# A change to a kernel

A Trainium2 kernel in raw Bass. Each change is traced through the code before it is run; then its result is given, and at the end why.

## The inputs

From the reference program:

~~~python
D_MODEL = 1024
BATCH = 1
SEQ = 256
DEPTH = 2
D_MIX = D_MODEL
D_ATTN = D_MIX // 2
D_CONV = D_MIX - D_ATTN
N_HEADS = 4
QK_NOPE = 128
QK_ROPE = 64
V_HEAD = D_ATTN // N_HEADS
Q_LORA = 256
KV_LORA = 128
CONV_WIDTH = 3
D_IN = Q_LORA + KV_LORA + QK_ROPE + 3 * D_CONV
ROPE_BASE = 10000.0
Q_BLOCK = 128
D_FF = 2816
N_EXPERTS = 8
TOP_K = 2
D_FF_EXPERT = 3584
N_DENSE = (DEPTH + 1) // 2
N_MOE = DEPTH // 2
RMS_EPS = 1e-6
LN_EPS = 1e-5
DEEPNORM_ALPHA = (2 * DEPTH) ** 0.25
DEEPNORM_BETA = (8 * DEPTH) ** -0.25
ADA_INIT_SCALE = 0.1
kernel_name = "hybrid_mla_shortconv_moe_deepnorm_adaln"
_drawn_inputs = setup_inputs
def setup_inputs(seed: int = 0) -> dict:
    key = jax.random.key(seed)
    ks = iter(jax.random.split(key, 32))
    nrm = lambda shape, std: jax.random.normal(next(ks), shape, jnp.float32) * std
    gain = lambda shape: 1.0 + nrm(shape, 0.01)
    L = DEPTH
    x = nrm((BATCH, SEQ, D_MODEL), 1.0)
    c = nrm((BATCH, D_MODEL), 1.0)
    positions = (jnp.arange(SEQ, dtype=jnp.int32)[None, :]
                 + jax.random.randint(next(ks), (BATCH, 1), 0, 1024, dtype=jnp.int32))
    b_ada = nrm((L, 6, D_MODEL), 0.01)
    b_ada = b_ada.at[:, 2].add(1.0).at[:, 5].add(1.0).reshape(L, 6 * D_MODEL)
    return {
        "x": x,
        "c": c,
        "positions": positions,
        "w_in": nrm((L, D_MODEL, D_IN), D_MODEL ** -0.5),
        "q_norm_g": gain((L, Q_LORA)),
        "kv_norm_g": gain((L, KV_LORA)),
        "w_uq": nrm((L, Q_LORA, N_HEADS * (QK_NOPE + QK_ROPE)), Q_LORA ** -0.5),
        "w_ukv": nrm((L, KV_LORA, N_HEADS * (QK_NOPE + V_HEAD)), KV_LORA ** -0.5),
        "conv_w": nrm((L, CONV_WIDTH, D_CONV), CONV_WIDTH ** -0.5),
        "mix_norm_g": gain((L, D_MIX)),
        "w_o": nrm((L, D_MIX, D_MODEL), D_MIX ** -0.5 * DEEPNORM_BETA),
        "w_ada": nrm((L, D_MODEL, 6 * D_MODEL), D_MODEL ** -0.5 * ADA_INIT_SCALE),
        "b_ada": b_ada,
        "ln1_g": gain((L, D_MODEL)),
        "ln1_b": nrm((L, D_MODEL), 0.01),
        "ln2_g": gain((L, D_MODEL)),
        "ln2_b": nrm((L, D_MODEL), 0.01),
        "ffn_w_gate": nrm((N_DENSE, D_MODEL, D_FF), D_MODEL ** -0.5),
        "ffn_w_up": nrm((N_DENSE, D_MODEL, D_FF), D_MODEL ** -0.5),
        "ffn_w_down": nrm((N_DENSE, D_FF, D_MODEL), D_FF ** -0.5 * DEEPNORM_BETA),
        "moe_router_w": nrm((N_MOE, D_MODEL, N_EXPERTS), D_MODEL ** -0.5),
        "moe_router_b": nrm((N_MOE, N_EXPERTS), 0.01),
        "moe_w_gate": nrm((N_MOE, N_EXPERTS, D_MODEL, D_FF_EXPERT), D_MODEL ** -0.5),
        "moe_w_up": nrm((N_MOE, N_EXPERTS, D_MODEL, D_FF_EXPERT), D_MODEL ** -0.5),
        "moe_w_down": nrm((N_MOE, N_EXPERTS, D_FF_EXPERT, D_MODEL), D_FF_EXPERT ** -0.5 * DEEPNORM_BETA),
    }
def setup_inputs(seed=0):
    import zlib
    import numpy as np
    out = dict(_drawn_inputs(seed))
    spreads = {}
    factors = {'q_norm_g': 6.894,
     'kv_norm_g': 8.0,
     'mix_norm_g': 8.0,
     'ln1_g': 2.713,
     'ln2_g': 3.415,
     'moe_router_b': 31.567,
     'ln2_b': 2.863}
    for name, (base, spread) in spreads.items():
        noise = np.random.default_rng([zlib.crc32(name.encode()), seed]).standard_normal(out[name].shape)
        drawn = base * np.exp(spread * noise) if base else spread * noise
        out[name] = __import__('jax').numpy.asarray(drawn.astype(out[name].dtype))
    for name, factor in factors.items():
        out[name] = (out[name] * factor).astype(out[name].dtype)
    return out
~~~

## The kernel

This version passes the check below. Parts that the changes do not touch are left out, as marked.

~~~python
from contextlib import ExitStack
import numpy as np
import concourse.bass as bass
from concourse import mybir
F32 = mybir.dt.float32
F32R = mybir.dt.float32r
I32 = mybir.dt.int32
ALU = mybir.AluOpType
ACT = mybir.ActivationFunctionType
AX_X = mybir.AxisListType.X
P = 128
D = 1024
KC = D // P
# ... lines 14 to 22 left out
FF = 2816
FF_STEPS = FF // 256
# ... lines 25 to 35 left out
RING = 7
SLOT = 4096
UNIT = 1024
SRING = 4
HEAD = 4
SCATTER_BANKS = ((5, 6), (7, 2))
GATE_BANKS = (0, 7)
FF_UNITS = 6 * FF_STEPS
E_UNITS = 12 * E_STEPS
E_LOADS = 3 * E_STEPS
SMALL = (("q_norm_g", Q_LORA // P), ("kv_norm_g", KV_LORA // P), ("mix_norm_g", KC), ("conv_w", 3 * CC),
         ("ln1_g", KC), ("ln1_b", KC), ("ln2_g", KC), ("ln2_b", KC))
PRM_AT = {name: KC + L * sum(rows for _, rows in SMALL[:n]) for n, (name, _) in enumerate(SMALL)}
PRM = KC + L * sum(rows for _, rows in SMALL)
PRM_LOADS = 1 + len(SMALL) + 1 + 1
# ... lines 51 to 61 stand in the diff
        scale = 2.0 ** (bits - 1 - np.floor(np.log2(abs(rest))))
        part = float(np.floor(rest * scale) / scale)
        parts.append(part)
        rest -= part
    parts.append(float(np.float32(rest)))
    return parts
def ff_first_unit(s):
    return 0 if s == 0 else 4 + 6 * (s - 1)
def moe_first_unit(j):
    return 0 if j == 0 else 8 + 12 * (j - 1)
def trunk(nc, a, out):
    with ExitStack() as ctx:
# ... lines 74 to 76 left out
        def sem(name):
            sems[name] = ctx.enter_context(nc.semaphore(name))
            return sems[name]
        ps = ctx.enter_context(nc.psum_tensor("ps", [P, 8, 512], F32))
        raw = sb("raw", [P, RING, SLOT])
# ... lines 82 to 93 left out
        before = sb("before", [P, P])
# ... lines 95 to 165 left out
        w_hi = sb("w_hi", [P, SRING, UNIT], F32R, ff)
        w_lo = sb("w_lo", [P, SRING, UNIT], F32R, ff)
        h_hi = sb("h_hi", [P, KC, T], F32R, ff)
        h_lo = sb("h_lo", [P, KC, T], F32R, ff)
        sil = sb("sil", [P, 512], stack=ff)
        hid_hi = sb("hid_hi", [P, 512], F32R, ff)
        hid_lo = sb("hid_lo", [P, 512], F32R, ff)
        hid = h_t[:, 4:8, P:T]
        sel = h_t[:, 0:2, P:T]
        sel_t = h_lo[:, 0:2, P:T]
        y_hi = (h_hi[:, 0:4, P:T], h_hi[:, 4:8, P:T])
        y_lo = (hid_hi, hid_lo)
        ff.close()
        moe_acc = yv
        xg_hi, xg_lo, xg = h_hi[:, :, 0:P], h_lo[:, :, 0:P], h_t[:, :, 0:P]
        slot_full = [sem(f"slot_full{k}") for k in range(RING)]
        ada_summed = sem("ada_summed")
        unit_hi, unit_lo, unit_used = sem("unit_hi"), sem("unit_lo"), sem("unit_used")
        prm_loaded, x_loaded, ln_loaded, rt_loaded = (sem("prm_loaded"), sem("x_loaded"), sem("ln_loaded"),
                                                      sem("rt_loaded"))
        const_order, consts = sem("const_order"), sem("consts")
        dve_order, act_order = sem("dve_order"), sem("act_order")
        bank7_full, bank7_free = sem("bank7_full"), sem("bank7_free")
        c_ready, angles, trig_ready = sem("c_ready"), sem("angles"), sem("trig_ready")
        xn_ready, gained, fold_ready = sem("xn_ready"), sem("gained"), sem("fold_ready")
        x_ready, xt_mm, ht_ready = sem("x_ready"), sem("xt_mm"), sem("ht_ready")
        ht2_ready, h_hi_ready, h_lo_ready = sem("ht2_ready"), sem("h_hi_ready"), sem("h_lo_ready")
        za_mm, zb_mm, zc_mm, zu_mm = sem("za_mm"), sem("zb_mm"), sem("zc_mm"), sem("zu_mm")
        gb_ready, gc_ready, cu_ready = sem("gb_ready"), sem("gc_ready"), sem("cu_ready")
# ... lines 195 to 214 left out
        xg_mm, xg_ready, xg_hi_ready, xg_lo_ready = (sem("xg_mm"), sem("xg_ready"), sem("xg_hi_ready"),
                                                     sem("xg_lo_ready"))
        y_ready, y_lo_ready, scatter_mm, acc_ready = (sem("y_ready"), sem("y_lo_ready"), sem("scatter_mm"),
                                                      sem("acc_ready"))
        xg2_ready, xg2_hi = sem("xg2_ready"), sem("xg2_hi")
        out_done = sem("out_done")
        def strip_src(l, n):
            return a["w_ada"][l][:, n * 512:(n + 1) * 512].rearrange("(c p) n -> p c n", p=P)
        def win_src(l, lo, hi):
            return a["w_in"][l][:, lo:hi].rearrange("(c p) n -> p c n", p=P)
# ... lines 225 to 231 stand in the diff
            load_ada(0, n)
        for l in range(L):
            z0 = ZA
# ... lines 235 to 250 stand in the diff
            load_pe(("oa", l), [(0, SLOT, 4, a["w_o"][l][0:512, :].rearrange("(c p) n -> p c n", p=P))],
                    (ya_mm, TT * (l + 1)))
            if l == 0:
                for s in range(FF_STEPS + 1):
                    if s < FF_STEPS:
                        cols = slice(s * 256, (s + 1) * 256)
                        loads.append((("gu", s), [
# ... lines 258 to 265 stand in the diff
                        loads.append((("dn", s - 1), [
                            (0, 2048, 2, a["ffn_w_down"][0][rows, :].rearrange("(c p) n -> p c n", p=P))],
                            (unit_lo, end)))
        place_of, full_at = {}, {}
        filled = [0] * RING
        for n, (name, parts, _) in enumerate(loads):
            filled[n % RING] += 16 * len(parts)
            place_of[name] = n % RING
            full_at[name] = filled[n % RING]
        L0 = len(loads)
        def slot_of(name):
            return raw[:, place_of[name], :]
        def wait_load(eng, name):
            eng.wait_ge(slot_full[place_of[name]], full_at[name])
        def moe_slot(m):
            return (L0 + m) % RING
        def moe_full(i, m):
            k = moe_slot(m)
            nth = sum(1 for q in range(m) if moe_slot(q) == k) + 1
            return i * (16 * (E_LOADS // RING)) + (filled[k] + 16 * nth)
        e_loads = []
        for j in range(E_STEPS + 1):
            if j < E_STEPS:
                e_loads += [("g", j), ("u", j)]
            if j >= 1:
                e_loads.append(("d", j - 1))
        def bank7(use):
            return BANK7.index(use)
# ... lines 294 to 298 left out
        def _(sp):
            sp.dma_start(prm_rows[0:KC, :], a["c"].rearrange("a (k p) -> (a k) p", p=P)).then_inc(prm_loaded, 16)
            for name, rows in SMALL:
                src = a[name].rearrange("l j (k p) -> (l j k) p" if name == "conv_w" else "l (k p) -> (l k) p", p=P)
                sp.dma_start(prm_rows[PRM_AT[name]:PRM_AT[name] + L * rows, :], src).then_inc(prm_loaded, 16)
            sp.dma_start(ada_bias[:, :, :], a["b_ada"].rearrange("l (k n) -> k l n", n=512)).then_inc(prm_loaded, 16)
            sp.dma_start(pos_i[:, :], a["positions"][0].rearrange("(t p) -> p t", p=P),
                          allow_slow_non_contiguous=True).then_inc(prm_loaded, 16)
            for n, (name, parts, _) in enumerate(loads):
                if n >= RING:
                    s, value = loads[n - RING][2]
                    sp.wait_ge(s, value)
                for lo, hi, chunks, src in parts:
                    dst = raw[:, n % RING, lo:hi].rearrange("p (c n) -> p c n", c=chunks)
                    sp.dma_start(dst, src).then_inc(slot_full[n % RING], 16)
                if name == ("ada", 0, 3):
                    for t in range(TT):
                        sp.dma_start(x_sb[:, t, :], a["x"][0, t * P:(t + 1) * P, :]).then_inc(x_loaded, 16)
            def expert_loads(i, e, first):
                for m, (kind, j) in enumerate(e_loads):
                    if first and m < RING:
                        s, value = loads[L0 + m - RING][2]
                        sp.wait_ge(s, value)
                    else:
                        sp.wait_ge(unit_lo, i * E_UNITS + (FF_UNITS + 4 * (m - RING + 1)))
                    if kind == "d":
                        src = a["moe_w_down"][0][bass.ds(e, 1), j * 512:(j + 1) * 512, :]
                        src = src.rearrange("a (c p) n -> p (a c) n", p=P)
                    else:
                        w = a["moe_w_gate"] if kind == "g" else a["moe_w_up"]
                        src = w[0][bass.ds(e, 1), :, j * 512:(j + 1) * 512].rearrange("a (c p) n -> p (a c) n", p=P)
                    k = moe_slot(m)
                    dst = raw[:, k, :].rearrange("p (c n) -> p c n", c=4 if kind == "d" else KC)
                    sp.dma_start(dst, src).then_inc(slot_full[k], 16)
            expert_loads(0, 0, True)
            with sp.Fori(1, E) as e:
                expert_loads(e, e, False)
            sp.wait_ge(plan_ready, 1)
            n_items = sp.value_load(plan_i[0:1, 0:1], min_val=E, max_val=ITEMS)
            for r in range(OVER):
                with sp.If(n_items > E + r):
                    e = sp.value_load(plan_i[0:1, 1 + r:2 + r], min_val=0, max_val=E - 1)
                    expert_loads(E + r, e, False)
            for t in range(TT):
                sp.wait_ge(x_ready, TT * (2 * L - 1) + t + 1)
                sp.dma_start(out[0, t * P:(t + 1) * P, :], x_sb[:, t, :]).then_inc(out_done, 16)
            sp.wait_ge(out_done, 16 * TT)
# ... lines 346 to 373 left out
        def _(act):
# ... lines 375 to 379 left out
            def drain_ada(l, n):
                use = bank7(("ada", l, n))
                act.wait_ge(bank7_full, use + 1)
                vec, half = n // 2, n % 2
                if vec in (2, 5):
                    act.activation((gate1 if vec == 2 else gate2)[:, half * 512:(half + 1) * 512], ps[:, 7, :], ACT.Copy).then_inc(bank7_free, 1)
                else:
                    row = {0: 0, 1: 1, 3: 2, 4: 3}[vec]
                    one = vec in (1, 4)
                    act.activation(modc[:, l, row, 4 * half:4 * half + 4], ps[:, 7, 0:4], ACT.Identity,
                                   bias=ones[:, 0:1] if one else eps[:, 2:3]).then_inc(bank7_free, 1)
            def modulate(v, l, row, last):
                if v == 0:
                    act.wait_ge(bank7_free, bank7(last) + 1)
                    shift, scale = modc[:, l, row, :], modc[:, l, row + 1, :]
                else:
                    act.wait_ge(fold_ready, v)
                    shift, scale = modf[:, v, 0, :], modf[:, v, 1, :]
                for n, c0 in enumerate((0, 4)):
                    act.wait_ge(xt_mm, KC * v + c0 + 2)
                    for c in (c0, c0 + 1):
                        act.activation(h_t[:, c, :], ps[:, c // 2, (c % 2) * T:(c % 2) * T + T], ACT.Identity,
                                       scale=scale[:, c:c + 1], bias=shift[:, c:c + 1]).then_inc(ht_ready, 1)
                    if v == 1:
                        act.wait_ge(ht_ready, KC // 2 * v + 2 * n + 2)
                        act.activation(h_hi[:, c0:c0 + 2, :], h_t[:, c0:c0 + 2, :], ACT.Copy).then_inc(h_hi_ready, 1)
# ... lines 406 to 411 left out
            def ln_rows(k):
                if k >= 1:
                    act.wait_ge(x_ready, TT * k)
                for dst, src in ((ln_g, a[f"ln{k % 2 + 1}_g"]), (ln_b, a[f"ln{k % 2 + 1}_b"])):
                    act.dma_start(dst[:, :], src[k // 2:k // 2 + 1, :].to_broadcast([P, D])).then_inc(ln_loaded, 16)
# ... lines 417 to 422 left out
            for n in range(4):
                drain_ada(0, n)
            def mixer(l):
                modulate(2 * l, l, 0, ("ada", l, 3))
# ... lines 427 to 437 left out
                               ACT.Copy).then_inc(gb_ready, 1)
                if l == 0:
                    drain_ada(0, 4)
                ln_rows(2 * l)
                act.wait_ge(zc_mm, l + 1)
                act.activation(gc_t[:, :, :].rearrange("p c t -> p (c t)"), ps[:, 2:4, :].rearrange("p b n -> p (b n)"),
                               ACT.Copy).then_inc(gc_ready, 1)
                act.wait_ge(znt_mm, l + 1)
                for k in range(2):
# ... lines 447 to 455 stand in the diff
                act.wait_ge(v_mm, l + 1)
                act.activation(v_sb[:, :, :], ps[:, 0:2, :], ACT.Copy).then_inc(v_ready, 1)
                act.wait_ge(conv_ready, l + 1)
                act.activation(sq[:, :, :], cv[:, :, :], ACT.Square).then_inc(conv_sq, 1)
                act.wait_ge(bank7_full, bank7(("ssq_conv", l)) + 1)
                act.activation(gstd[:, 0, :], ps[:, 7, 0:TT], ACT.Sqrt, scale=1.0 / D_CONV,
                               bias=eps[:, 0:1]).then_inc(bank7_free, 1)
                for t in range(TT):
                    act.wait_ge(max_ready, TT * l + t + 1)
                    p = p0 if t == 0 else p1
                    for h in range(HEADS):
                        e = act.activation(p[:, h, :], p[:, h, :], ACT.Exp, scale=SCALE, bias=nmx[:, t, h:h + 1],
                                           accum_out=den[:, t, h:h + 1])
                    e.then_inc(exp_ready, 1)
                act.wait_ge(grr_ready, l + 1)
                if l >= 1:
                    act.wait_ge(x_ready, TT * 2 * l)
                for t in range(TT):
                    act.wait_ge(yc_mm, TT * l + t + 1)
                    for half, bank in enumerate(((0, 1), (3, 6))[t]):
# ... lines 476 to 482 stand in the diff
                act.wait_ge(pt_mm, 3 * l + 3)
                act.activation(p_t1[:, :, :], ps[:, 3, :].rearrange("p (h q) -> p h q", h=HEADS), ACT.Copy).then_inc(pt_ready, 1)
                act.wait_ge(attn_mm, l + 1)
                act.activation(sq[:, 0:2, :], ps[:, 2, :].rearrange("p (h q) -> p h q", h=2), ACT.Square)
                act.activation(sq[:, 2:4, :], ps[:, 4, :].rearrange("p (h q) -> p h q", h=2), ACT.Square).then_inc(attn_sq, 1)
                act.wait_ge(bank7_full, bank7(("ssq_attn", l)) + 1)
                act.activation(gstd[:, 1, :], ps[:, 7, 0:TT], ACT.Sqrt, scale=1.0 / 512,
# ... lines 490 to 496 stand in the diff
                    act.wait_ge(hid_done, s)
                act.activation(sil[:, :], ps[:, 0, :], ACT.Silu).then_inc(silu_done, 1)
            def ff_hid(s):
                act.wait_ge(hid_done, s + 1)
                if s >= 1:
                    act.wait_ge(unit_used, ff_first_unit(s + 1))
                act.activation(hid_hi[:, :].rearrange("p (f n) -> p f n", f=4), hid, ACT.Copy).then_inc(hid_hi_ready, 1)
            def ff_unit(name, lo, u):
                if lo == 0:
                    wait_load(act, name)
# ... lines 507 to 533 stand in the diff
            modulate(3, 1, 2, ("ada", 1, 9))
            def moe_hi(i, k):
                m = k // 4
                if k % 4 == 0:
                    act.wait_ge(slot_full[moe_slot(m)], moe_full(i, m))
                act.wait_ge(unit_used, i * E_UNITS + (FF_UNITS + k - SRING + 1))
                act.activation(w_hi[:, (FF_UNITS + k) % SRING, :],
                               raw[:, moe_slot(m), (k % 4) * UNIT:(k % 4 + 1) * UNIT], ACT.Copy).then_inc(unit_hi, 1)
            for k in range(HEAD):
                moe_hi(0, k)
# ... lines 544 to 555 left out
            def item(i, head, tail):
                after = {}
                for j in range(E_STEPS):
                    after.setdefault(moe_first_unit(j) + 6, []).insert(0, ("silu", j))
                    after.setdefault(moe_first_unit(j + 1) + 6 if j < E_STEPS - 1 else E_UNITS - 2, []).append(("hidt", j))
                for k in range(HEAD if head else 0, E_UNITS):
                    moe_hi(i, k)
                    for what, j in after.get(k, ()):
                        if what == "silu":
                            act.wait_ge(unit_used, i * E_UNITS + (FF_UNITS + moe_first_unit(j) + 4))
                            act.wait_ge(hid_done, i * E_STEPS + (FF_STEPS + j))
# ... lines 567 to 584 left out
            n_items = act.value_load(plan_i[0:1, 0:1], min_val=E, max_val=ITEMS)
            for r in range(OVER):
                with act.If(n_items > E + r):
                    item(E + r, False, False)
            layer_std(3)
        @block.vector
        def _(dve):
            count = [0]
            def link(ins):
                count[0] += 1
# ... lines 595 to 608 stand in the diff
                        ins = dve.scalar_tensor_tensor(acc, w[:, c, :], c_act[:, c:c + 1], acc, ALU.mult, ALU.add)
                    if c < KC - 1:
                        link(ins)
                    else:
                        ins.then_inc(ada_summed, 1)
            def ada(l, n):
                ada_part(l, n, 0, KC)
            def modulate(v, l, row, last):
                if v == 0:
                    dve.wait_ge(bank7_free, bank7(last) + 1)
                    shift, scale = modc[:, l, row, :], modc[:, l, row + 1, :]
                else:
                    shift, scale = modf[:, v, 0, :], modf[:, v, 1, :]
                for n, c0 in enumerate((2, 6)):
                    dve.wait_ge(xt_mm, KC * v + c0 + 2)
                    for c in (c0, c0 + 1):
                        dve.tensor_scalar(h_t[:, c, :], ps[:, c // 2, (c % 2) * T:(c % 2) * T + T],
                                          scale[:, c:c + 1], shift[:, c:c + 1], ALU.mult,
                                          ALU.add).then_inc(ht2_ready, 1)
                    if v == 1:
                        dve.wait_ge(ht2_ready, KC // 2 * v + 2 * n + 2)
                        link(dve.tensor_copy(h_hi[:, c0:c0 + 2, :], h_t[:, c0:c0 + 2, :]))
                        for c1 in (c0, c0 - 2):
                            if c1 == c0 - 2:
                                dve.wait_ge(h_hi_ready, n + 1)
                            dve.tensor_tensor(h_lo[:, c1:c1 + 2, :], h_t[:, c1:c1 + 2, :],
                                              h_hi[:, c1:c1 + 2, :].bitcast(F32), ALU.subtract).then_inc(h_lo_ready, 1)
# ... lines 636 to 694 left out
            def mixer(l):
                modulate(2 * l, l, 0, ("ada", l, 3))
                dve.wait_ge(rms_ready, l + 1)
                link(dve.reciprocal(rrms[:, :, :], rms[:, :, :]))
                for t in range(TT):
                    dve.tensor_scalar(zn[:, t, 0:Q_LORA], ps[:, 4 + t, 0:Q_LORA], rrms[:, 0, t:t + 1], None, ALU.mult)
                    dve.tensor_scalar(zn[:, t, Q_LORA:], ps[:, 4 + t, Q_LORA:Q_LORA + KV_LORA],
                                      rrms[:, 1, t:t + 1], None, ALU.mult)
                if l == 0:
                    dve.wait_ge(trig_ready, 1)
                k0 = Q_LORA + KV_LORA
                link(dve.memset(kr[:, :, :, :, :], 0.0))
# ... lines 707 to 715 stand in the diff
                                  ALU.mult).then_inc(cu_ready, 1)
                dve.wait_ge(qr_mm, l + 1)
                q = ps[:, 6, :].rearrange("p (t h r) -> p t h r", t=TT, h=HEADS)
                for t in range(TT):
                    cos = trig[:, 0, t:t + 1, :].to_broadcast([P, HEADS, HALF])
                    sin = trig[:, 1, t:t + 1, :].to_broadcast([P, HEADS, HALF])
                    ins = rotate(qr[:, t, :, 0:HALF], qr[:, t, :, HALF:], q[:, t, :, 0:HALF], q[:, t, :, HALF:],
                                 cos, sin, [rp_q[:, k, t] for k in range(4)])
                ins.then_inc(qr_ready, 1)
                dve.wait_ge(kn_mm, l + 1)
# ... lines 726 to 735 left out
                    dve.wait_ge(dve_order, count[0])
                    for c in range(CC):
                        dve.scalar_tensor_tensor(cv[:, c, :], cu[:, c, j:j + T], prm_col(l, "conv_w", j * CC + c),
                                                 cv[:, c, :], ALU.mult, ALU.add).then_inc(dve_order, 1)
                    count[0] += CC
                dve.wait_ge(dve_order, count[0])
                dve.wait_ge(gb_ready, l + 1)
                dve.tensor_tensor(cv[:, :, :], cv[:, :, :], gb_t[:, :, :], ALU.mult).then_inc(conv_ready, 1)
                dve.wait_ge(conv_ready, l + 1)
# ... lines 745 to 751 stand in the diff
                link(dve.tensor_tensor(p0[:, :, :], ps[:, 2, :].rearrange("p (h s) -> p h s", h=HEADS), mask, ALU.add))
                link(dve.tensor_reduce(mx[:, 0, :], p0[:, :, :], AX_X, ALU.max))
                dve.tensor_scalar(nmx[:, 0, :], mx[:, 0, :], -SCALE, None, ALU.mult).then_inc(max_ready, 1)
                dve.wait_ge(score_mm, TT * l + 2)
                s1 = ps[:, 4:6, :].rearrange("p b (h s) -> p (b h) s", h=2)
                dve.tensor_copy(p1[:, :, 0:P], s1[:, :, 0:P])
                link(dve.tensor_tensor(p1[:, :, P:T], s1[:, :, P:T], mask, ALU.add))
                link(dve.tensor_reduce(mx[:, 1, :], p1[:, :, :], AX_X, ALU.max))
                dve.tensor_scalar(nmx[:, 1, :], mx[:, 1, :], -SCALE, None, ALU.mult).then_inc(max_ready, 1)
                dve.wait_ge(bank7_free, bank7(("ssq_conv", l)) + 1)
# ... lines 762 to 784 left out
                dve.wait_ge(bank7_free, bank7(("ssq_attn", l)) + 1)
                link(dve.reciprocal(grr[:, 1, :], gstd[:, 1, :]))
                def gated(t):
                    dve.wait_ge(ya_mm, TT * l + t + 1)
                    b = (0, 5)[t]
                    tmp = att_tmp[t]
                    link(dve.scalar_tensor_tensor(tmp, ps[:, b:b + 2, :].rearrange("p b n -> p (b n)"),
                                                  grr[:, 1, t:t + 1], gate1[:, :], ALU.mult, ALU.mult))
                    link(dve.tensor_tensor(yv[:, t, :], yv[:, t, :], tmp, ALU.add))
                fold(2 * l + 1)
# ... lines 795 to 801 stand in the diff
                                  w_hi[:, u % SRING, :].bitcast(F32), ALU.subtract).then_inc(unit_lo, 1)
            def hidden(n):
                dve.wait_ge(silu_done, n + 1)
                dve.tensor_tensor(hid, ps[:, 1, :].rearrange("p (f n) -> p f n", f=4),
                                  sil[:, :].rearrange("p (f n) -> p f n", f=4), ALU.mult).then_inc(hid_done, 1)
            def hidden_lo(n, value):
                dve.wait_ge(hid_hi_ready, n + 1)
# ... lines 809 to 823 stand in the diff
                        ff_unit(("dn", s - 1), k * UNIT, u + k)
                if s < FF_STEPS:
                    if s >= 1:
                        dve.wait_ge(hid_lo_ready, s)
                    hidden(s)
                else:
                    hidden_lo(s - 1, hid)
            dve.wait_ge(unit_used, FF_UNITS)
            dve.wait_ge(bank7_free, bank7(("ada", 0, 11)) + 1)
# ... lines 833 to 840 left out
            modulate(3, 1, 2, ("ada", 1, 9))
            def moe_lo(i, k):
# ... lines 843 to 845 left out
                dve.tensor_tensor(w_lo[:, q, :], raw[:, moe_slot(m), (k % 4) * UNIT:(k % 4 + 1) * UNIT],
# ... lines 847 to 933 left out
            def item(i, head, tail):
                after = {}
                for j in range(E_STEPS):
                    after.setdefault(moe_first_unit(j) + 9, []).append(("hid", j))
                    after.setdefault(moe_first_unit(j + 1) + 6 if j < E_STEPS - 1 else E_UNITS - 2, []).append(("hidt", j))
                for k in range(HEAD if head else 0, E_UNITS):
                    moe_lo(i, k)
                    for what, j in after.get(k, ()):
                        if what == "hid":
                            dve.wait_ge(unit_used, i * E_UNITS + (FF_UNITS + moe_first_unit(j) + 8))
                            hidden(i * E_STEPS + (FF_STEPS + j))
                        else:
                            hidden_lo(i * E_STEPS + (FF_STEPS + j), ps[:, 2, :].rearrange("p (f n) -> p f n", f=4))
# ... lines 947 to 985 left out
        def _(pe):
# ... lines 987 to 990 left out
            def ada(l, n):
                k = ADA_ORDER.index(("ada", l, n))
                pe.wait_ge(ada_summed, k + 1)
                use_bank7(("ada", l, n))
                acc = ada_acc[:, k % 2, :]
                if n // 2 in (2, 5):
                    pe.matmul(ps[:, 7, :], ones[:, :], acc, start=True, stop=False)
                    m = pe.matmul(ps[:, 7, :], ident[0:STRIPS, n:n + 1].to_broadcast([STRIPS, P]),
                                  ada_bias[:, l, :], start=False, stop=True)
                else:
                    for c in range(4):
                        cols = slice(c * P, (c + 1) * P)
                        pe.matmul(ps[:, 7, c:c + 1], acc[:, cols], ones[:, 0:1], start=True, stop=False)
                        m = pe.matmul(ps[:, 7, c:c + 1], ada_bias[:, l, cols], ident[0:STRIPS, n:n + 1],
                                      start=False, stop=True)
                m.then_inc(bank7_full, 1)
# ... lines 1007 to 1022 left out
            def mixer(l):
# ... lines 1024 to 1042 left out
                if l == 0:
                    ada(0, 4)
                channels(("wc", l), 2).then_inc(zc_mm, 1)
                pe.wait_ge(zn_ready, l + 1)
                for k in range(2):
                    for t in range(TT):
                        pe.transpose(ps[:, 4, k * T + t * P:k * T + (t + 1) * P], zn[:, t, k * P:(k + 1) * P], ident[:, :])
                for t in range(TT):
                    pe.transpose(ps[:, 5, t * P:(t + 1) * P], zn[:, t, Q_LORA:], ident[:, :])
                    for k in range(2):
# ... lines 1053 to 1066 stand in the diff
                pe.wait_ge(znt_ready, l + 1)
                for t in range(TT):
                    for c in range(2):
                        m = pe.matmul(ps[:, 6, t * T:(t + 1) * T], cq_t[:, c, t * P:(t + 1) * P], uq[:, c, :, NOPE:],
                                      start=(c == 0), stop=(c == 1))
                m.then_inc(qr_mm, 1)
                pe.wait_ge(gc_ready, l + 1)
                for h in range(HEADS):
                    for c in range(2):
                        m = pe.matmul(ps[:, 2 + h // 2, (h % 2) * T:(h % 2 + 1) * T], uq[:, c, h, 0:NOPE], cq_t[:, c, :],
# ... lines 1077 to 1104 left out
                use_bank7(("ssq_conv", l))
                for t in range(TT):
                    for c in range(CC):
                        m = pe.matmul(ps[:, 7, t:t + 1], sq[:, c, t * P:(t + 1) * P], ones[:, 0:1],
                                      start=(c == 0), stop=(c == CC - 1))
                m.then_inc(bank7_full, 1)
                pe.wait_ge(conv_scaled, l + 1)
                pe.wait_ge(v_ready, l + 1)
                wait_load(pe, ("oc", l))
                oc = slot_of(("oc", l)).rearrange("p (c n) -> p c n", c=4)
                for t in range(TT):
                    for half, bank in enumerate(((0, 1), (3, 6))[t]):
                        for c in range(CC):
# ... lines 1118 to 1124 stand in the diff
                for h in range(HEADS):
                    m = pe.transpose(ps[:, 0, h * P:(h + 1) * P], p0[:, h, :], ident[:, :])
                m.then_inc(pt_mm, 1)
                pe.wait_ge(prob_ready, TT * l + 2)
                pe.wait_ge(yc_ready, TT * l + 2)
                for bank, s in ((1, 0), (3, 1)):
                    for h in range(HEADS):
                        m = pe.transpose(ps[:, bank, h * P:(h + 1) * P], p1[:, h, s * P:(s + 1) * P], ident[:, :])
                    m.then_inc(pt_mm, 1)
                pe.wait_ge(pt_ready, 3 * (l + 1))
# ... lines 1135 to 1140 left out
                use_bank7(("ssq_attn", l))
# ... lines 1142 to 1155 left out
            def three(o, x_hi, x_lo, hi, lo, first, last):
                pe.matmul(o, x_lo, hi, start=first, stop=False, skip_group_check=True)
                pe.matmul(o, x_hi, lo, start=False, stop=False, skip_group_check=True)
# ... lines 1159 to 1161 left out
            def ff_rows(s, what, bank):
                for k in range(2):
# ... lines 1164 to 1168 left out
                    lo = w_lo[:, u % SRING, :].rearrange("p (c n) -> p c n", c=4)
                    for f in range(2):
                        for c in range(4):
                            cc, cols = 4 * k + c, slice(f * P, (f + 1) * P)
                            m = three(ps[:, bank, f * T:(f + 1) * T], hi[:, c, cols], lo[:, c, cols],
# ... lines 1174 to 1176 left out
            def ff_down(s):
                pe.wait_ge(hid_lo_ready, s + 1)
                for f in range(2):
                    u = (ff_first_unit(s + 1) + 4 if s < FF_STEPS - 1 else FF_UNITS - 2) + f
                    pe.wait_ge(unit_lo, u + 1)
                    for t in range(TT):
                        x = slice(f * T + t * P, f * T + (t + 1) * P)
                        for half in range(2):
                            cols = slice(half * 512, (half + 1) * 512)
                            m = three(ps[:, 3 + 2 * t + half, :], hid_hi[:, x], hid_lo[:, x], w_hi[:, u % SRING, cols],
                                      w_lo[:, u % SRING, cols], s == 0 and f == 0, s == FF_STEPS - 1 and f == 1)
                    m.then_inc(unit_used, 1)
# ... lines 1189 to 1205 stand in the diff
            turn_input(3)
            pe.wait_ge(ht_ready, 2 * KC)
            pe.wait_ge(ht2_ready, 2 * KC)
            pe.wait_ge(rt_loaded, 32)
            for t in range(TT):
                o = ps[:, 4, t * E:(t + 1) * E]
                for c in range(KC):
                    pe.matmul(o, h_t[:, c, t * P:(t + 1) * P], router_w[:, c, :], start=(c == 0), stop=False)
                m = pe.matmul(o, ones[0:1, :], router_b[:, :], start=False, stop=True)
            m.then_inc(logit_mm, 1)
# ... lines 1216 to 1228 left out
            pe.wait_ge(bank7_free, len(BANK7))
            pe.wait_ge(x_ready, TT * (2 * L - 1))
            gather(0)
            def item(i):
# ... lines 1233 to 1245 left out
                def turn(j):
                    pe.wait_ge(hid_done, steps + (FF_STEPS + j + 1))
                    pe.wait_ge(hid_lo_ready, steps + (FF_STEPS + j))
# ... lines 1249 to 1251 left out
                def down(j):
                    pe.wait_ge(hid_lo_ready, steps + (FF_STEPS + j + 1))
# ... lines 1254 to 1261 left out
                for j in range(E_STEPS):
                    if j == 1:
                        pe.wait_ge(acc_ready, i * 4 + 1)
                    else:
                        pe.wait_ge(silu_done, steps + (FF_STEPS + max(j - 1, 0)))
# ... lines 1267 to 1316 left out
~~~

## The check

Each version is built for the chip and then run in the instruction-level simulator with its race detector on. The run must end, and the outputs must be finite and agree with the reference within bounds. A version can fail by a data race, a semaphore race, a deadlock, NaN or inf, wrong values, a read of memory that it has not written, or a refusal by the build. The simulator fills memory that was never written with NaN and refuses most reads of bytes that still belong to an earlier tile.

## Change 1, to the kernel above

~~~diff
--- before.py
+++ after.py
@@ -51,11 +51,11 @@
 STRIPS = 6 * D // 512
 BANK7 = ["params"] + [("ada", 0, n) for n in range(4)]
 BANK7 += [("ada", 0, n) for n in range(4, 9)] + [("ssq_conv", 0), ("ada", 0, 9), ("ssq_attn", 0)]
-BANK7 += [("ada", 0, 10), ("ada", 0, 11)] + [("ada", 1, n) for n in range(10)]
-BANK7 += [("ssq_conv", 1), ("ada", 1, 10), ("ada", 1, 11), ("ssq_attn", 1)]
+BANK7 += [("ada", 0, 10), ("ada", 0, 11)] + [("ada", 1, n) for n in range(11)]
+BANK7 += [("ssq_conv", 1), ("ada", 1, 11), ("ssq_attn", 1)]
 ADA_ORDER = [u for u in BANK7 if u[0] == "ada"]
-FF_ADA = {s: [("ada", 1, s - 1)] for s in range(1, FF_STEPS)}
-FF_ADA[0] = [("ada", 0, 10), ("ada", 0, 11)]
+FF_ADA = [("ada", 0, 10), ("ada", 0, 11)] + [("ada", 1, n) for n in range(FF_STEPS - 2)]
+MIX_ADA = (((5, 6), (7, 8), (9,)), ((), (9, 10), (11,)))
 def split2pi():
     parts, rest = [], TWO_PI
     for bits in (8, 9, 9):
@@ -225,7 +225,10 @@
         loads = []
         def load_ada(l, n):
             k = ADA_ORDER.index(("ada", l, n))
-            loads.append((("ada", l, n), [(0, 4096, KC, strip_src(l, n))], (ada_summed, k + 1)))
+            src, parts = strip_src(l, n), 2 if k < 4 else 1
+            loads.append((("ada", l, n), [(q * SLOT // parts, (q + 1) * SLOT // parts, KC // parts,
+                                           src[:, q * KC // parts:(q + 1) * KC // parts, :]) for q in range(parts)],
+                          (ada_summed, k + 1)))
         def load_pe(name, parts, released):
             loads.append((name, parts, released))
         for n in range(4):
@@ -235,16 +238,14 @@
             load_pe(("wa", l), [(0, KC * ZA, KC, win_src(l, 0, ZA))], (za_mm, TT * (l + 1)))
             load_pe(("wb", l), [(0, SLOT, KC, win_src(l, z0, z0 + D_CONV))], (zb_mm, l + 1))
             load_pe(("wc", l), [(0, SLOT, KC, win_src(l, z0 + D_CONV, z0 + 2 * D_CONV))], (zc_mm, l + 1))
-            if l == 0:
-                for n in (4, 5, 6):
-                    load_ada(0, n)
+            for n in ((4,) if l == 0 else ()) + MIX_ADA[l][0]:
+                load_ada(l, n)
             load_pe(("wu", l), [(0, SLOT, KC, win_src(l, z0 + 2 * D_CONV, z0 + 3 * D_CONV))], (zu_mm, l + 1))
-            if l == 0:
-                for n in (7, 8):
-                    load_ada(0, n)
+            for n in MIX_ADA[l][1]:
+                load_ada(l, n)
             load_pe(("qkv", l), [(0, 2 * 768, 2, a["w_uq"][l].rearrange("(c p) n -> p c n", p=P)),
                                  (2 * 768, 2 * 768 + 1024, 1, a["w_ukv"][l].rearrange("(c p) n -> p c n", p=P))], (v_mm, l + 1))
-            for n in ((9,), (10, 11))[l]:
+            for n in MIX_ADA[l][2]:
                 load_ada(l, n)
             load_pe(("oc", l), [(0, SLOT, 4, a["w_o"][l][512:1024, :].rearrange("(c p) n -> p c n", p=P))],
                     (yc_mm, TT * (l + 1)))
@@ -258,8 +259,8 @@
                             (0, 2048, KC, a["ffn_w_gate"][0][:, cols].rearrange("(c p) n -> p c n", p=P)),
                             (2048, 4096, KC, a["ffn_w_up"][0][:, cols].rearrange("(c p) n -> p c n", p=P))],
                             (unit_lo, ff_first_unit(s) + 4)))
-                    for strip in FF_ADA.get(s, ()):
-                        load_ada(*strip[1:])
+                    if s < FF_STEPS:
+                        load_ada(*FF_ADA[s][1:])
                     if s >= 1:
                         rows = slice((s - 1) * 256, s * 256)
                         end = ff_first_unit(s) + 6 if s < FF_STEPS else FF_UNITS
@@ -447,9 +448,8 @@
                     act.activation(cq_t[:, k, :], ps[:, 4, k * T:(k + 1) * T], ACT.Copy, scale=prm_col(l, "q_norm_g", k))
                 act.activation(ckv_t[:, :], ps[:, 5, 0:T], ACT.Copy, scale=prm_col(l, "kv_norm_g"))
                 act.activation(kr_t[:, :, :].rearrange("p a t -> p (a t)"), ps[:, 6, :], ACT.Copy).then_inc(znt_ready, 1)
-                if l == 0:
-                    for n in range(5, 9):
-                        drain_ada(0, n)
+                for n in MIX_ADA[l][0] + MIX_ADA[l][1]:
+                    drain_ada(l, n)
                 act.wait_ge(qn_mm, l + 1)
                 act.activation(qn_t[:, :, :].rearrange("p c t -> p (c t)"), ps[:, 2:4, :].rearrange("p b n -> p (b n)"),
                                ACT.Copy).then_inc(qn_ready, 1)
@@ -476,7 +476,7 @@
                         e = act.activation(yv[:, t, half * 512:(half + 1) * 512], ps[:, bank, :], ACT.Copy,
                                            scale=grr[:, 0, t:t + 1])
                     e.then_inc(yc_ready, 1)
-                for n in ((9,), (10, 11))[l]:
+                for n in MIX_ADA[l][2]:
                     drain_ada(l, n)
                 act.wait_ge(pt_mm, 3 * l + 1)
                 act.activation(p_t0[:, :, 0:P], ps[:, 0, :].rearrange("p (h q) -> p h q", h=HEADS), ACT.Copy).then_inc(pt_ready, 1)
@@ -490,7 +490,6 @@
                                bias=eps[:, 0:1]).then_inc(bank7_free, 1)
                 layer_std(2 * l)
             mixer(0)
-            modulate(1, 0, 2, ("ada", 0, 9))
             def ff_silu(s):
                 act.wait_ge(unit_used, ff_first_unit(s) + 4)
                 if s >= 1:
@@ -507,27 +506,27 @@
                 if u >= SRING:
                     act.wait_ge(unit_used, u - SRING + 1)
                 act.activation(w_hi[:, u % SRING, :], slot_of(name)[:, lo:lo + UNIT], ACT.Copy).then_inc(unit_hi, 1)
+            ff_unit(("gu", 0), 0, 0)
+            modulate(1, 0, 2, ("ada", 0, 9))
             for s in range(FF_STEPS + 1):
                 u = ff_first_unit(s)
                 if s < FF_STEPS:
-                    for k in range(4):
+                    for k in range(1 if s == 0 else 0, 4):
                         ff_unit(("gu", s), k * UNIT, u + k)
                         if s >= 1 and k == 2:
                             ff_hid(s - 1)
                     if s >= 1:
-                        for strip in FF_ADA[s - 1]:
-                            drain_ada(*strip[1:])
+                        drain_ada(*FF_ADA[s - 1][1:])
                     u += 4
                 if s >= 1:
                     for k in range(2):
                         ff_unit(("dn", s - 1), k * UNIT, u + k)
                 if s == FF_STEPS:
                     ff_hid(s - 1)
-                    for strip in FF_ADA[s - 1]:
-                        drain_ada(*strip[1:])
+                    drain_ada(*FF_ADA[s - 1][1:])
                 if s < FF_STEPS:
                     ff_silu(s)
-                if s == 0:
+                if s == 2:
                     ln_rows(1)
             layer_std(1)
             mixer(1)
@@ -595,14 +594,16 @@
                 ins.then_inc(dve_order, 1)
                 dve.wait_ge(dve_order, count[0])
             def ada_part(l, n, first, last):
-                k = ADA_ORDER.index(("ada", l, n))
+                k, name = ADA_ORDER.index(("ada", l, n)), ("ada", l, n)
                 w = slot_of(("ada", l, n)).rearrange("p (c n) -> p c n", c=KC)
                 acc = ada_acc[:, k % 2, :]
                 if first == 0:
-                    wait_load(dve, ("ada", l, n))
+                    dve.wait_ge(slot_full[place_of[name]], full_at[name] - (16 if k < 4 else 0))
                     if k >= 2:
                         dve.wait_ge(bank7_full, bank7(ADA_ORDER[k - 2]) + 1)
                 for c in range(first, last):
+                    if c == KC // 2 and k < 4:
+                        wait_load(dve, name)
                     if c == 0:
                         ins = dve.tensor_scalar(acc, w[:, 0, :], c_act[:, 0:1], None, ALU.mult)
                     else:
@@ -707,9 +708,8 @@
                 link(rotate(kr[:, :, 0, 0, 0:HALF], kr[:, :, 0, 0, HALF:], ps[:, 4:6, k0:k0 + HALF],
                             ps[:, 4:6, k0 + HALF:k0 + ROPE], trig[:, 0], trig[:, 1], [rp_k[:, k] for k in range(4)]))
                 dve.tensor_copy(kr[:, :, 1, 1, :], kr[:, :, 0, 0, :]).then_inc(zn_ready, 1)
-                if l == 0:
-                    for n in range(4, 9):
-                        ada(0, n)
+                for n in ((4,) if l == 0 else ()) + MIX_ADA[l][0] + MIX_ADA[l][1]:
+                    ada(l, n)
                 dve.wait_ge(zu_mm, l + 1)
                 dve.wait_ge(gc_ready, l + 1)
                 dve.tensor_tensor(cu[:, :, 2:], ps[:, 0:2, :].rearrange("p b (c t) -> p (b c) t", c=2), gc_t[:, :, :],
@@ -745,7 +745,7 @@
                 for c in range(CC):
                     ins = dve.tensor_scalar(cv_t[:, c, :], cv[:, c, :], prm_col(l, "mix_norm_g", 4 + c), None, ALU.mult)
                 ins.then_inc(conv_scaled, 1)
-                for n in ((9,), (10, 11))[l]:
+                for n in MIX_ADA[l][2]:
                     ada(l, n)
                 dve.wait_ge(score_mm, TT * l + 1)
                 mask = causal[:, :].rearrange("p (a s) -> p a s", a=1).to_broadcast([P, HEADS, P])
@@ -795,7 +795,6 @@
                 layer_norm(2 * l, gated)
             dve.wait_ge(x_loaded, 16 * TT)
             mixer(0)
-            modulate(1, 0, 2, ("ada", 0, 9))
             def ff_unit(name, lo, u):
                 dve.wait_ge(unit_hi, u + 1)
                 dve.tensor_tensor(w_lo[:, u % SRING, :], slot_of(name)[:, lo:lo + UNIT],
@@ -809,15 +808,17 @@
                 dve.tensor_tensor(hid_lo[:, :].rearrange("p (f n) -> p f n", f=4), value,
                                   hid_hi[:, :].bitcast(F32).rearrange("p (f n) -> p f n", f=4),
                                   ALU.subtract).then_inc(hid_lo_ready, 1)
+            ff_unit(("gu", 0), 0, 0)
+            modulate(1, 0, 2, ("ada", 0, 9))
             for s in range(FF_STEPS + 1):
                 u = ff_first_unit(s)
                 if s < FF_STEPS:
                     for k in range(4):
-                        ff_unit(("gu", s), k * UNIT, u + k)
+                        if u + k > 0:
+                            ff_unit(("gu", s), k * UNIT, u + k)
                         if s >= 1 and k == 2:
                             hidden_lo(s - 1, hid)
-                        for strip in FF_ADA[s]:
-                            ada_part(*strip[1:], 2 * k, 2 * k + 2)
+                        ada_part(*FF_ADA[s][1:], 2 * k, 2 * k + 2)
                     u += 4
                 if s >= 1:
                     for k in range(2):
@@ -1053,14 +1054,12 @@
                         m = pe.transpose(ps[:, 6, k * T + t * P:k * T + (t + 1) * P],
                                          kr[:, t, k, :, :].rearrange("p a r -> p (a r)"), ident[:, :])
                 m.then_inc(znt_mm, 1)
-                if l == 0:
-                    ada(0, 5)
-                    ada(0, 6)
+                for n in MIX_ADA[l][0]:
+                    ada(l, n)
                 pe.wait_ge(gb_ready, l + 1)
                 channels(("wu", l), 0).then_inc(zu_mm, 1)
-                if l == 0:
-                    ada(0, 7)
-                    ada(0, 8)
+                for n in MIX_ADA[l][1]:
+                    ada(l, n)
                 wait_load(pe, ("qkv", l))
                 uq = slot_of(("qkv", l))[:, 0:2 * 768].rearrange("p (c h n) -> p c h n", c=2, h=HEADS)
                 ukv = slot_of(("qkv", l))[:, 2 * 768:2 * 768 + 1024].rearrange("p (h n) -> p h n", h=HEADS)
@@ -1118,7 +1117,7 @@
                             m = pe.matmul(ps[:, bank, :], cv_t[:, c, t * P:(t + 1) * P], oc[:, c, half * 512:(half + 1) * 512],
                                           start=(c == 0), stop=(c == CC - 1))
                     m.then_inc(yc_mm, 1)
-                for n in ((9,), (10, 11))[l]:
+                for n in MIX_ADA[l][2]:
                     ada(l, n)
                 pe.wait_ge(prob_ready, TT * l + 1)
                 pe.wait_ge(yc_ready, TT * l + 1)
@@ -1189,17 +1188,14 @@
             for s in range(FF_STEPS + 1):
                 if s < FF_STEPS:
                     if s >= 1:
-                        ada(*FF_ADA[s - 1][0][1:])
+                        ada(*FF_ADA[s - 1][1:])
                         pe.wait_ge(silu_done, s)
                     ff_rows(s, 0, 0)
                     if s >= 1:
-                        for strip in FF_ADA[s - 1][1:]:
-                            ada(*strip[1:])
                         pe.wait_ge(hid_done, s)
                     ff_rows(s, 1, 1)
                 else:
-                    for strip in FF_ADA[s - 1]:
-                        ada(*strip[1:])
+                    ada(*FF_ADA[s - 1][1:])
                 if s >= 1:
                     ff_down(s - 1)
             mixer(1)
~~~

### Trace

1. The hunks in order.
   - Constants: `BANK7` moves `("ada", 1, 10)` ahead of `ssq_conv 1`. `FF_ADA` becomes a list of single strips, and `MIX_ADA` lists the mixer strips.
   - `load_ada`: strips with k < 4 are loaded as two DMAs into `raw` halves, both on one `slot_full`.
   - Loads in the mixers and FF: strip order in the `raw` ring.
   - ACT mixer: `drain_ada` through bank 7 into `modc`, `gate1`, `gate2`.
   - ACT FF: unit 0 moves before `modulate(1)` (`w_hi` slot 0, `unit_hi`). Drains are one per step, and `ln_rows(1)` moves to s == 2.
   - DVE `ada_part`: first wait at `full_at - 16`, second at c == 4.
   - DVE mixer and FF: the same strip order. Unit 0 moves early (`w_lo` slot 0, `unit_lo`).
   - PE: `ada` calls follow the new order (bank 7).

2. Strip lists. `FF_STEPS` = 2816/256 = 11. `FF_ADA` has 2 + 9 = 11 entries: (0,10), (0,11), (1,0)..(1,8). The largest index used is 10, both by DVE at s = 10 and by `FF_ADA[s - 1]` at s = 11. `MIX_ADA[1]` gives 9, 10 and then 11. All 12 strips of each layer occur once. The `BANK7` order matches PE: layer 1 runs 9 and 10 between `wu` and `qkv`, then `ssq_conv`, 11, `ssq_attn`. This closes.

3. Can the load ring deadlock? Load numbers: ada 0-3 at 0..3; wa, wb, wc at 4..6; ada 4-6 at 7..9; wu 10; ada 7, 8 at 11, 12; qkv 13; ada 9 at 14; oc 15; oa 16; gu0 17; ada(0,10) 18; gu1 19; ada(0,11) 20; dn0 21. In the middle, gu4 is 28 and waits for load 21, dn0, which is consumed well earlier. At the end dn10 is 49; wa, wb, wc, wu of layer 1 are 50..53; strips 9 and 10 are 54 and 55; qkv 56; strip 11 57; oc 58; oa 59. Load 54 waits for 47, strip (1,8), summed during s = 10. Load 56 waits for 49, dn10, released at unit 66. Load 57 waits for 50, wa1. None waits for a later consumer. The total stays 60, because FF loses one strip and mixer 1 gains one, so the expert loads keep their slots.

4. Does the bank 7 handshake of layer 1 stall? DVE runs strips 9 and 10 after `zn_ready`. Strip 10 waits for `bank7_full` of (1,8), raised by PE at s = 11. PE runs both after `wu`, and that needs `gb_ready`, which ACT raises earlier. ACT drains them after `znt_ready`, whose `znt_mm` PE raises before `wu`. Then comes `qn_mm`, which PE reaches after the strips. No cycle is visible.

5. `gate2` is now written by the drain of (1,10) ahead of `act.wait_ge(x_ready, TT * 2 * l)`. Can DVE still read the layer 0 gate there? ACT has already passed `modulate(2, ...)`, with `act.wait_ge(xt_mm, KC * v + c0 + 2)` at v = 2. These are transposes of the normalised rows, which follow the feed-forward gating on DVE. The gating lines are left out, but the data chain through PE puts its reads first. `modc` for strip 9 is used by the fold for v = 3 after `bank7_free` of `ssq_attn 1`, a later use of the bank. This closes on the printed waits.

6. FF steps. At s = 0 DVE sums (0,10) in four pairs of chunks. PE multiplies it at s = 1 before `silu_done`, and ACT drains it at s = 1 after four units. At s = 2 DVE's strip waits for `bank7_full` of the strip at s = 0, raised by PE at the start of s = 1. At s = 11 PE and ACT take (1,8). Bank 7 alternates write and drain each step, so this closes.

7. Early unit 0. ACT waits for gu0 (load 17, gated by `zu_mm`) and needs no `unit_used`, then raises `unit_hi` to 1. DVE waits `unit_hi, u + 1` = 1 and raises `unit_lo` to 1. The later loops skip it: `range(1 if s == 0 else 0, 4)` on ACT and `if u + k > 0` on DVE. The order of units stays 0, 1, 2, 3. Which mixer buffer shares bytes with `w_hi` slot 0 or `w_lo` slot 0 is in left-out lines. ACT is past `layer_std(0)` and DVE past its `layer_norm` there, so no fault can be shown from this.

8. `ln_rows(1)` at s = 2 still waits `x_ready` >= 2 before overwriting `ln_g`. It is issued before `layer_std(1)`, and `ln_loaded` receives the same increments. The removed earlier wait at s = 0 guarded no printed write between s = 0 and s = 2 other than that DMA.

9. Shapes of the split strip. `parts` = 2 for k = 0..3: columns 0..2048 and 2048..4096, four chunks of 512 each, from `src[:, 0:4, :]` and `src[:, 4:8, :]`. The bytes match `w[:, c, :]` on the reading side. `filled[n]` becomes 32 in slots 0..3 and later totals follow from `len(parts)`, so whole-slot waits stay right.

10. The first-half wait. SP issues both parts with no wait between them: `for lo, hi, chunks, src in parts:` then `sp.dma_start(dst, src).then_inc(slot_full[n % RING], 16)`. For strip 0 the semaphore `slot_full[0]` goes from 0 to 32. DVE waits `full_at[name] - (16 if k < 4 else 0)` = 16 and then reads `w[:, 0, :]` to `w[:, 3, :]`. Does 16 mean that the first DMA landed? Each DMA's 16 is made of +1s from engines that finish independently. The Trainium skill's DMA page states that completion is not FIFO per issuing engine. It also says that when two DMAs in flight share one semaphore, a wait for the first 16 can pass on the second DMA's early increments, and it asks for one semaphore per in-flight slot.

11. Does anything else order the halves? Both go through SP, but the same page says that one queue does not order two DMAs. For n < 7 SP waits for nothing between loads, so both parts are in flight together. The second wait at c == 4, `wait_load(dve, name)` at 32, is sound for chunks 4..7 but comes after the reads of chunks 0..3. The same holds for k = 1, 2, 3 with slots 1..3.

12. Do other partial waits of this kind occur in the printed code? `qkv` and `gu` have two parts but are waited at the full total. `x_loaded` is waited at `16 * TT`, and `out_done` at its full total. A reused slot's next load is issued only after its release, so earlier totals are settled. The partial wait at 16 of 32 is new.

13. Weighing. Ring order, bank 7 order, gates and unit counts close. The early unit is unsettled only through left-out allocations. The first-half wait on `slot_full[0]` is reached with the first strip on every schedule, and increments of either DMA can meet it. The forecast is a semaphore race there; an SBUF data race on the first half would be its consequence.

Verdict before the run: it fails with a semaphore race (chance of passing: 9 in 100).

### Result

The version failed with a semaphore race.

~~~text
SemaphoreRace: DVE (I-2698) waits for semaphore $100 slot_full0 >= 16, which can be met by SP (I-63) (incremented it to 16) and also by SP (I-64) (incremented it to 32): on hardware the wait may pass after either.
~~~

## Trying a fix

Step 10 names it: DVE's I-2698 is strip 0's first wait, `slot_full0` >= 16, and SP's I-63 and I-64 are the two halves sharing that count. Each first half of strips 0 to 3 needs its own semaphore; the totals then count only the second half.

~~~diff
--- before.py
+++ after.py
@@ -180,4 +180,5 @@
         xg_hi, xg_lo, xg = h_hi[:, :, 0:P], h_lo[:, :, 0:P], h_t[:, :, 0:P]
         slot_full = [sem(f"slot_full{k}") for k in range(RING)]
+        half_full = [sem(f"half_full{k}") for k in range(4)]
         ada_summed = sem("ada_summed")
         unit_hi, unit_lo, unit_used = sem("unit_hi"), sem("unit_lo"), sem("unit_used")
@@ -271,5 +272,5 @@
         filled = [0] * RING
         for n, (name, parts, _) in enumerate(loads):
-            filled[n % RING] += 16 * len(parts)
+            filled[n % RING] += 16 * (1 if n < 4 else len(parts))
             place_of[name] = n % RING
             full_at[name] = filled[n % RING]
@@ -312,5 +313,6 @@
                 for lo, hi, chunks, src in parts:
                     dst = raw[:, n % RING, lo:hi].rearrange("p (c n) -> p c n", c=chunks)
-                    sp.dma_start(dst, src).then_inc(slot_full[n % RING], 16)
+                    full = half_full[n] if n < 4 and lo == 0 else slot_full[n % RING]
+                    sp.dma_start(dst, src).then_inc(full, 16)
                 if name == ("ada", 0, 3):
                     for t in range(TT):
@@ -599,5 +601,8 @@
                 acc = ada_acc[:, k % 2, :]
                 if first == 0:
-                    dve.wait_ge(slot_full[place_of[name]], full_at[name] - (16 if k < 4 else 0))
+                    if k < 4:
+                        dve.wait_ge(half_full[k], 16)
+                    else:
+                        wait_load(dve, name)
                     if k >= 2:
                         dve.wait_ge(bank7_full, bank7(ADA_ORDER[k - 2]) + 1)
~~~

Each `half_full` receives exactly one DMA's 16, and `slot_full` of slots 0 to 3 receives 16 from the second half, so neither wait has a second source. A reload follows `ada_summed`, which follows both waits. `filled` carries the smaller totals into `full_at` and `moe_full`. Four more semaphores are a small risk. The larger one is the early unit 0, whose overlap with mixer buffers rests on left-out lines. Chance of passing: 80 in 100.

The patched version passed the check.

The run confirms that separate semaphores remove the reported race and that the smaller totals fit the later loads; the patched version was not run on a chip. The patch cures the fault. It keeps both halves in flight, and the wait before chunk 4, and costs four semaphores. All four split strips are mended together. The early unit 0 passed along with them, but no run tested that hunk alone.

## Why change 1 failed

The deciding rule is on the Trainium skill's DMA page: a DMA's count is made of +1s from engines that finish independently, so two DMAs in flight on one semaphore can let the lower wait pass early. Before the change, each strip was one DMA, waited for at its full total. A chip would be exposed too: that page reports stale data observed on trn2 from this sharing.

The trace in hindsight. The forecast was right. Steps 10 and 11 decided it, and both hold. Step 5 rests on left-out gating lines, and step 7 on left-out allocations; the failing message settles neither. The patched version keeps the strip order and the early unit and passes, which supports both for the simulator only.

To carry over. When several DMAs increment one semaphore, as the parts of a split load do here, check every wait below the full total: unless the increments that the wait does not count are ordered after the wait, or after the increments that it counts, a partial count does not show which DMA landed.
